# A change to a kernel

A Trainium2 kernel in Tile. Each change is traced through the code before it is run; then its result is given, and at the end why.

## The inputs

From the reference program:

~~~python
D_MODEL = 1024
BATCH = 1
SEQ = 1024
DEPTH = 1
GRID_W = 64
CTX_LEN = 256
N_FOURIER_GROUPS = 4
FOURIER_GROUP_W = 128
FOURIER_W = N_FOURIER_GROUPS * FOURIER_GROUP_W
N_HEADS = 8
QK_NOPE = 64
QK_ROPE = 32
HEAD_QK = QK_NOPE + QK_ROPE
V_DIM = 64
Q_LORA = 256
KV_LORA = 128
MLA_W = N_HEADS * V_DIM
N_BRANCH = 2
D_FF = 4 * D_MODEL
D_IN = FOURIER_W + Q_LORA + KV_LORA + QK_ROPE + N_BRANCH * D_MODEL
ROPE_THETA = 10000.0
Q_BLOCK = 128
EPS = 1e-6
kernel_name = "hybrid_fourier_mla_dit_block"
_drawn_inputs = setup_inputs
def setup_inputs(seed: int = 0) -> dict:
    key = jax.random.key(seed)
    ks = jax.random.split(key, 24)
    D, L = D_MODEL, DEPTH
    def w(k, shape, fan_in, mult=1.0):
        return jax.random.normal(k, shape, jnp.float32) * (mult * fan_in ** -0.5)
    def gain(k, shape):
        return 1.0 + 0.05 * jax.random.normal(k, shape, jnp.float32)
    return {
        "x": jax.random.normal(ks[0], (BATCH, SEQ, D), jnp.float32),
        "c": jax.random.normal(ks[1], (BATCH, D), jnp.float32),
        "ctx": jax.random.normal(ks[2], (BATCH, CTX_LEN, D), jnp.float32),
        "c_ctx": jax.random.normal(ks[3], (D,), jnp.float32),
        "ada_w": w(ks[4], (L, D, 6 * D), D, 0.5),
        "ada_b": 0.02 * jax.random.normal(ks[5], (L, 6 * D), jnp.float32),
        "norm1_g": gain(ks[6], (L, D)),
        "norm2_g": gain(ks[7], (L, D)),
        "w_in": w(ks[8], (L, D, D_IN), D),
        "b_gate": 0.02 * jax.random.normal(ks[9], (L, N_BRANCH * D), jnp.float32),
        "w_fourier": w(ks[10], (L, FOURIER_W, D), FOURIER_W),
        "q_norm_g": gain(ks[11], (L, Q_LORA)),
        "w_qb": w(ks[12], (L, Q_LORA, N_HEADS * HEAD_QK), Q_LORA),
        "kv_norm_g": gain(ks[13], (L, KV_LORA)),
        "w_kvb": w(ks[14], (L, KV_LORA, N_HEADS * (QK_NOPE + V_DIM)), KV_LORA),
        "q_gain": gain(ks[15], (L, HEAD_QK)),
        "k_gain": gain(ks[16], (L, HEAD_QK)),
        "w_mla_o": w(ks[17], (L, MLA_W, D), MLA_W),
        "w_out": w(ks[18], (L, D, D), D),
        "w_up": w(ks[19], (L, D, D_FF), D),
        "w_down": w(ks[20], (L, D_FF, D), D_FF),
    }
def setup_inputs(seed=0):
    import zlib
    import numpy as np
    out = dict(_drawn_inputs(seed))
    spreads = {}
    factors = {'ctx': 8.0,
     'c_ctx': 6.662,
     'norm1_g': 7.972,
     'b_gate': 23.109,
     'q_norm_g': 8.0,
     'w_qb': 3.945,
     'kv_norm_g': 8.0,
     'q_gain': 8.0,
     'k_gain': 8.0,
     'norm2_g': 4.965}
    for name, (base, spread) in spreads.items():
        noise = np.random.default_rng([zlib.crc32(name.encode()), seed]).standard_normal(out[name].shape)
        drawn = base * np.exp(spread * noise) if base else spread * noise
        out[name] = __import__('jax').numpy.asarray(drawn.astype(out[name].dtype))
    for name, factor in factors.items():
        out[name] = (out[name] * factor).astype(out[name].dtype)
    return out
~~~

## The kernel

This version passes the check below. Parts that the changes do not touch are left out, as marked.

~~~python
import math
from contextlib import ExitStack
import concourse.bass as bass
import concourse.tile as tile
from concourse import mybir
from concourse._compat import with_exitstack
from concourse.masks import make_identity
F32 = mybir.dt.float32
F32R = mybir.dt.float32r
F16 = mybir.dt.float16
BF16 = mybir.dt.bfloat16
I32 = mybir.dt.int32
AF = mybir.ActivationFunctionType
ALU = mybir.AluOpType
AX = mybir.AxisListType
P = 128
T = 1024
HF = 512
NC_ = 256
KB = 8
NH = 8
EPS = 1e-6
ADAB, N1G, N2G, BG, QNG, KVNG, QG, KG, KN = 0, 48, 56, 64, 80, 82, 83, 84, 85
LN_PS = 14.0 * math.log(2.0)
@with_exitstack
def hybrid_layer_kernel(ctx, tc, xT, ctxT, cvec, cctx, adaw, smalls, w_in, w_qb, w_kvk, w_kvv, w_fo, w_f64,
                        w_mo, w_out, w_up, w_dn, tab, cch, sch, cpos, spos, alt, out):
    nc = tc.nc
    cst = ctx.enter_context(tc.tile_pool(name="cst", bufs=1))
    heap = ctx.enter_context(tc.tile_pool(name="heap", bufs=1))
    ps = ctx.enter_context(tc.tile_pool(name="ps", bufs=1, space=bass.MemoryType.PSUM))
    dp = ctx.enter_context(tc.tile_pool(name="dp", bufs=1, space=bass.MemoryType.DRAM))
    cnt = [0]
    def nm(s):
        cnt[0] += 1
        return f"{s}{cnt[0]}"
    def U(shape=(P, HF), dt=F32):
        return heap.tile(list(shape), dt, name=nm("u"), tag="u", bufs=56)
    def Tm(shape=(P, HF), dt=F32):
        return heap.tile(list(shape), dt, name=nm("t"), tag="t", bufs=8)
    def AB(shape, dt=F32):
        return heap.tile(list(shape), dt, name=nm("ab"), tag="ab", bufs=5)
    PB = {"p0": 2, "p1": 3, "p2": 2, "p3": 1}
    CYC = ["p0", "p1", "p2", "p0", "p1", "p2", "p1", "p3"]
    cyc = [0]
    def PS(tag=None, shape=(P, HF)):
        if tag is None:
            tag = CYC[cyc[0] % 8]
            cyc[0] += 1
        return ps.tile(list(shape), F32, name=nm("ps"), tag=tag, bufs=PB[tag])
    def D(shape, dt=F32):
        return dp.tile(list(shape), dt, name=nm("d"))
    def f32(ap):
        return ap.bitcast(F32)
    def mm(o, l, r, start, stop):
        nc.tensor.matmul(o, lhsT=l, rhs=r, start=start, stop=stop)
    def mm3(o, trip, start=True, stop=True):
        n = len(trip)
        for i, (lh, ll, rh, rl) in enumerate(trip):
            mm(o, lh, rh, start and i == 0, False)
            mm(o, lh, rl, False, False)
            mm(o, ll, rh, False, stop and i == n - 1)
    def tt(o, a, b, op, eng=None):
        (eng or nc.vector).tensor_tensor(out=o, in0=a, in1=b, op=op)
    def stt(o, a, s, b, op0, op1):
        nc.vector.scalar_tensor_tensor(out=o, in0=a, scalar=s, in1=b, op0=op0, op1=op1)
    def act(o, i, f, **k):
        nc.scalar.activation(out=o, in_=i, func=f, **k)
    def split(src, h, l, eng=None):
        act(h, src, AF.Copy)
        tt(l, src, f32(h), ALU.subtract, eng)
    def wsplit(src, rows=P, cols=T):
        raw = heap.tile([rows, cols], F32, name=nm("wr"), tag="wr", bufs=3)
        nc.sync.dma_start(out=raw, in_=src)
        h = heap.tile([rows, cols], F32R, name=nm("wh"), tag="wh", bufs=4)
        l = heap.tile([rows, cols], F32R, name=nm("wl"), tag="wl", bufs=4)
        split(raw, h, l)
        return h, l
    def rchain(pin, inv, rows, n, mk):
        v = mk((rows, n))
        nc.vector.tensor_scalar(out=v, in0=pin, scalar1=inv, scalar2=EPS, op0=ALU.mult, op1=ALU.add)
        y = mk((rows, n))
        act(y, v, AF.Abs_reciprocal_sqrt)
        s = mk((rows, n))
        act(s, y, AF.Square)
        stt(v, v, -0.5, s, ALU.mult, ALU.mult)
        stt(s, v, 1.5, y, ALU.add, ALU.mult)
        return s
    sm = cst.tile([P, 86], F32, name="sm")
    nc.sync.dma_start(out=sm, in_=smalls)
    ones = cst.tile([P, P], F32, name="ones")
    nc.vector.memset(ones, 1.0)
    onesr = cst.tile([P, P], F32R, name="onesr")
    act(onesr, ones, AF.Copy)
    ident = cst.tile([P, P], F32, name="ident")
    make_identity(nc, ident)
    adam = cst.tile([P, 48], F32, name="adam")
    adac = cst.tile([P, 16], F32, name="adac")
    ax = cst.tile([P, 8], F32, name="ax")
    ac = cst.tile([P, 8], F32, name="ac")
    ax2 = cst.tile([P, 8], F32, name="ax2")
    g1h = cst.tile([P, 8], F32, name="g1h")
    bg2 = cst.tile([P, 16], F32, name="bg2")
    nc.vector.tensor_scalar_mul(out=bg2, in0=sm[:, BG:BG + 16], scalar1=0.5)
    qgs = cst.tile([P, 1], F32, name="qgs")
    nc.vector.tensor_scalar_mul(out=qgs, in0=sm[:, QG:QG + 1], scalar1=96.0 ** -0.5)
    lnps = cst.tile([P, 1], F32, name="lnps")
    nc.vector.memset(lnps, LN_PS)
    selq = cst.tile([P, 15], F32, name="selq")
    nc.vector.memset(selq, 0.0)
    nc.vector.memset(selq[:, 7:8], 1.0)
    selk = cst.tile([P, 14], F32, name="selk")
    nc.vector.memset(selk, 0.0)
    nc.vector.memset(selk[0:64, 6:7], 1.0)
    nc.vector.memset(selk[64:128, 7:8], 1.0)
    tabt = cst.tile([P, T], F32, name="tabt")
    def silu_of(src):
        s = heap.tile([P, T], F32, name=nm("sil"), tag="sil", bufs=1)
        nc.sync.dma_start(out=s, in_=src.broadcast_to([P, T]))
        act(s, s, AF.Silu)
        return s
    def ada(sil, blk, col):
        raw = heap.tile([P, T], F32, name=nm("wr"), tag="wr", bufs=3)
        nc.sync.dma_start(out=raw, in_=adaw[blk])
        junk = Tm((P, T), BF16)
        nc.vector.tensor_tensor_reduce(out=junk, in0=raw, in1=sil, scale=1.0, scalar=sm[:, ADAB + blk:ADAB + blk + 1],
                                       op0=ALU.mult, op1=ALU.add, accum_out=col)
    def stats_mm(o, sqs):
        for i, s in enumerate(sqs):
            mm(o, ones, s, i == 0, i == len(sqs) - 1)
    def modul(xk, a, R, b, h, l, n=HF):
        t = Tm((P, n))
        stt(t, xk, a, R, ALU.mult, ALU.mult)
        act(h, t, AF.Identity, bias=b)
        stt(l, t, b, f32(h), ALU.add, ALU.subtract)
    gate_d = [[D([P, HF]) for _ in range(2)] for _ in range(16)]
    wq_d = [[D([96, HF]) for _ in range(2)] for _ in range(NH)]
    CN = [HF, HF, NC_]
    wk_d = [[D([P, CN[c]]) for c in range(3)] for _ in range(4)]
    kro_d = [D([32, CN[c]]) for c in range(3)]
    rq_d = [D([8, HF]) for _ in range(2)]
    rk_d = [D([8, CN[c]]) for c in range(3)]
    p_d = [D([P, 514]) for _ in range(2)] + [D([4, 514])]
    q_d = [D([P, HF]) for _ in range(2)]
    sil = silu_of(cvec)
    hxh = [[None, None] for _ in range(KB)]
    hxl = [[None, None] for _ in range(KB)]
    def x_stats(half):
        xs = []
        pst = PS("p3")
        for k in range(KB):
            x = U()
            nc.sync.dma_start(out=x, in_=xT[k][:, half * HF:(half + 1) * HF])
            xs.append(x)
            sq = Tm()
            act(sq, x, AF.Square)
            mm(pst, ones, sq, k == 0, k == KB - 1)
        R = rchain(pst, 1.0 / T, P, HF, U)
        return xs, R
    def hx_make(k, half, xs, R):
        h, l = U(dt=F32R), U(dt=F32R)
        modul(xs[k], ax[:, k:k + 1], R, adam[:, k:k + 1], h, l)
        hxh[k][half], hxl[k][half] = h, l
    xs0, R0 = x_stats(0)
    w4 = [wsplit(w_in[b]) for b in range(4)]
    acc4 = [PS(t) for t in ("p0", "p0", "p1", "p1")]
    for k in range(KB):
        ada(sil, 8 + k, adam[:, 8 + k:9 + k])
        stt(ax[:, k:k + 1], adam[:, 8 + k:9 + k], 1.0, sm[:, N1G + k:N1G + k + 1], ALU.add, ALU.mult)
        ada(sil, k, adam[:, k:k + 1])
        hx_make(k, 0, xs0, R0)
        for b in range(4):
            wh, wl = w4[b]
            mm3(acc4[b], [(wh[:, k * P:(k + 1) * P], wl[:, k * P:(k + 1) * P], hxh[k][0], hxl[k][0])],
                k == 0, k == KB - 1)
    nc.sync.dma_start(out=tabt, in_=tab)
    xs1, R1 = x_stats(1)
    for k in range(KB):
        hx_make(k, 1, xs1, R1)
    def blk_mm(o, w, ah, al):
        wh, wl = w
        mm3(o, [(wh[:, k * P:(k + 1) * P], wl[:, k * P:(k + 1) * P], ah[k], al[k]) for k in range(len(ah))])
    hx_h = [[hxh[k][hf] for k in range(KB)] for hf in range(2)]
    hx_l = [[hxl[k][hf] for k in range(KB)] for hf in range(2)]
    kvl_h, kvl_l = [None] * 3, [None] * 3
    ql_h = [[None] * 2, [None] * 2]
    ql_l = [[None] * 2, [None] * 2]
    krsq = [None] * 3
    def kv_evac(pt, c):
        n = CN[c]
        raw = Tm((P, n))
        act(raw, pt[:, :n], AF.Copy)
        sq = Tm((P, n))
        act(sq, raw, AF.Square)
        pst = PS("p3")
        mm(pst[:, :n], ones, sq, True, True)
        R = rchain(pst[:, :n], 1.0 / P, P, n, Tm)
        stt(raw, raw, sm[:, KVNG:KVNG + 1], R, ALU.mult, ALU.mult)
        kvl_h[c], kvl_l[c] = U((P, n), F32R), U((P, n), F32R)
        split(raw, kvl_h[c], kvl_l[c])
    def kr_evac(pt, c):
        n = CN[c]
        sq = U((P, n))
        act(sq[64:96], pt[64:96, :n], AF.Square)
        krsq[c] = sq
        o = Tm((P, n))
        if c < 2:
            t2 = Tm((P, n))
            cs = slice(c * HF, c * HF + n)
            stt(o[64:96], pt[64:96, :n], sm[64:96, KG:KG + 1], tabt[64:96, cs], ALU.mult, ALU.mult)
            stt(t2[64:96], pt[96:128, :n], sm[96:128, KG:KG + 1], tabt[96:128, cs], ALU.mult, ALU.mult)
            tt(o[64:96], o[64:96], t2[64:96], ALU.add)
        else:
            nc.vector.tensor_scalar_mul(out=o[64:96], in0=pt[64:96, :n], scalar1=sm[64:96, KG:KG + 1])
        nc.sync.dma_start(out=kro_d[c], in_=o[64:96])
    def ql_evac(pts, c):
        raws, sqs = [], []
        for p in pts:
            raw = Tm()
            act(raw, p, AF.Copy)
            sq = Tm()
            act(sq, raw, AF.Square)
            raws.append(raw)
            sqs.append(sq)
        pst = PS("p3")
        stats_mm(pst, sqs)
        R = rchain(pst, 1.0 / 256, P, HF, Tm)
        for i in range(2):
            stt(raws[i], raws[i], sm[:, QNG + i:QNG + i + 1], R, ALU.mult, ALU.mult)
            ql_h[c][i], ql_l[c][i] = U(dt=F32R), U(dt=F32R)
            split(raws[i], ql_h[c][i], ql_l[c][i])
    kv_evac(acc4[0], 0)
    kr_evac(acc4[1], 0)
    ql_evac(acc4[2:4], 0)
    acc4 = []
    for b, t in enumerate(("p0", "p0", "p1", "p1")):
        p = PS(t)
        blk_mm(p, w4[b], hx_h[1], hx_l[1])
        acc4.append(p)
    kv_evac(acc4[0], 1)
    kr_evac(acc4[1], 1)
    ql_evac(acc4[2:4], 1)
    ccht = cst.tile([P, 65], F32, name="ccht")
    nc.sync.dma_start(out=ccht, in_=cch)
    scht = cst.tile([P, 64], F32, name="scht")
    nc.sync.dma_start(out=scht, in_=sch)
    Ah, Al = AB((P, 4, 260), F32R), AB((P, 4, 260), F32R)
    Bh, Bl = AB((P, 4, 256), F32R), AB((P, 4, 256), F32R)
    a5 = U((1, 2, 260), F32R)
    gcyc = [0]
    def gtag():
        gcyc[0] += 1
        return ("p0", "p1", "p0", "p1", "p1")[gcyc[0] % 5]
    def f_group(g):
        w = wsplit(w_in[4 + g])
        pts = []
        for hf in (1, 0):
            p = PS(gtag())
            blk_mm(p, w, hx_h[hf], hx_l[hf])
            pts.append(p)
            if hf == 1:
                f1 = Tm()
                act(f1, p, AF.Copy)
        p0 = pts[1]
        fe, fo = Tm(), Tm()
        act(fe[:, 0:1], p0[:, 0:1], AF.Copy)
        nc.gpsimd.memset(fo[:, 0:1], 0.0)
        tt(fe[:, 1:], p0[:, 1:], f1[:, 1:], ALU.add)
        tt(fo[:, 1:], p0[:, 1:], f1[:, 1:], ALU.subtract)
        pa, pb = PS("p2"), PS("p2")
        pav = pa[:, 0:260].rearrange("p (n c) -> p n c", c=65)
        pbv = pb[:, 0:256].rearrange("p (n c) -> p n c", c=64)
        p5 = PS("p3")
        mm(p5[0:1, 0:65], f1[:, 0:1], ccht, True, True)
        for n in range(4):
            mm(pav[:, n], fe[:, n * P:(n + 1) * P], ccht, True, True)
            mm(pbv[:, n], fo[:, n * P:(n + 1) * P], scht, True, True)
        for o, i in ((Ah[:, :, g * 64:(g + 1) * 64], pav[:, :, 0:64]), (Ah[:, :, 256 + g:257 + g], pav[:, :, 64:65]),
                     (Bh[:, :, g * 64:(g + 1) * 64], pbv),
                     (a5[:, 0, g * 64:(g + 1) * 64], p5[0:1, 0:64]), (a5[:, 0, 256 + g:257 + g], p5[0:1, 64:65])):
            act(o, i, AF.Copy)
        for o, i, h in ((Al[:, :, g * 64:(g + 1) * 64], pav[:, :, 0:64], Ah[:, :, g * 64:(g + 1) * 64]),
                        (Al[:, :, 256 + g:257 + g], pav[:, :, 64:65], Ah[:, :, 256 + g:257 + g]),
                        (Bl[:, :, g * 64:(g + 1) * 64], pbv, Bh[:, :, g * 64:(g + 1) * 64]),
                        (a5[:, 1, g * 64:(g + 1) * 64], p5[0:1, 0:64], a5[:, 0, g * 64:(g + 1) * 64]),
                        (a5[:, 1, 256 + g:257 + g], p5[0:1, 64:65], a5[:, 0, 256 + g:257 + g])):
            tt(o, i, f32(h), ALU.subtract)
    def gate(i):
        w = wsplit(w_in[8 + i])
        for hf in range(2):
            p = PS(gtag())
            blk_mm(p, w, hx_h[hf], hx_l[hf])
            g = Tm()
            act(g, p, AF.Tanh, scale=0.5, bias=bg2[:, i:i + 1])
            nc.sync.dma_start(out=gate_d[i][hf], in_=g)
    def dft_c():
        th, tl = [], []
        for n in range(4):
            raw = Tm((P, 514))
            nc.sync.dma_start(out=raw, in_=cpos[n])
            h, l = U((P, 514), F32R), U((P, 514), F32R)
            split(raw, h, l)
            th.append(h)
            tl.append(l)
        raw = Tm((1, 514))
        nc.sync.dma_start(out=raw, in_=alt)
        ar = U((1, 514), F32R)
        act(ar, raw, AF.Copy)
        for m, (lo, hi) in enumerate(((0, 128), (128, 256), (256, 260))):
            M = hi - lo
            s = Tm((M, 514))
            for c0, c1 in ((0, 258), (258, 514)):
                p = PS("p2")
                o = p[0:M, 0:c1 - c0]
                mm3(o, [(Ah[:, n, lo:hi], Al[:, n, lo:hi], th[n][:, c0:c1], tl[n][:, c0:c1]) for n in range(4)],
                    True, False)
                mm(o, a5[:, 0, lo:hi], ar[:, c0:c1], False, False)
                mm(o, a5[:, 1, lo:hi], ar[:, c0:c1], False, True)
                act(s[:, c0:c1], o, AF.Copy)
            nc.sync.dma_start(out=p_d[m], in_=s)
    def dft_s():
        th, tl = [], []
        for n in range(4):
            raw = Tm()
            nc.sync.dma_start(out=raw, in_=spos[n])
            h, l = U((P, HF), F32R), U((P, HF), F32R)
            split(raw, h, l)
            th.append(h)
            tl.append(l)
        for m in range(2):
            p = PS("p2")
            mm3(p, [(Bh[:, n, m * P:(m + 1) * P], Bl[:, n, m * P:(m + 1) * P], th[n], tl[n]) for n in range(4)])
            s = Tm()
            act(s, p, AF.Copy)
            nc.sync.dma_start(out=q_d[m], in_=s)
    def context():
        sc = silu_of(cctx)
        for k in range(KB):
            ada(sc, 8 + k, adac[:, 8 + k:9 + k])
            stt(ac[:, k:k + 1], adac[:, 8 + k:9 + k], 1.0, sm[:, N1G + k:N1G + k + 1], ALU.add, ALU.mult)
            ada(sc, k, adac[:, k:k + 1])
        yield
        cr = []
        pst = PS("p3")
        for j in range(4):
            c = U((P, 2, NC_))
            for i in range(2):
                nc.sync.dma_start(out=c[:, i], in_=ctxT[2 * j + i])
            cr.append(c)
            sq = Tm((P, 2, NC_))
            act(sq, c, AF.Square)
            for i in range(2):
                mm(pst[:, :NC_], ones, sq[:, i], j == 0 and i == 0, j == 3 and i == 1)
        R = rchain(pst[:, :NC_], 1.0 / T, P, NC_, Tm)
        yield
        hch, hcl = [], []
        for j in range(4):
            h, l = U((P, 2, NC_), F32R), U((P, 2, NC_), F32R)
            for i in range(2):
                k = 2 * j + i
                modul(cr[j][:, i], ac[:, k:k + 1], R, adac[:, k:k + 1], h[:, i], l[:, i], NC_)
                hch.append(h[:, i])
                hcl.append(l[:, i])
        for b, ev in ((0, kv_evac), (1, kr_evac)):
            w = wsplit(w_in[b])
            p = PS("p2")
            blk_mm(p[:, :NC_], w, hch, hcl)
            ev(p, 2)
            yield
    VT = [None] * 5
    inv8 = cst.tile([P, 8], F32, name="inv8")
    def kv_prep():
        wv = Tm()
        nc.sync.dma_start(out=wv, in_=w_kvv)
        sq = Tm()
        act(sq, wv, AF.Square, scale=sm[:, KVNG:KVNG + 1])
        s8 = cst.tile([P, 8], F32, name="s8")
        nc.vector.tensor_reduce(out=s8, in_=sq.rearrange("p (h d) -> p h d", d=64), op=ALU.add, axis=AX.X)
        p8 = PS("p3")
        mm(p8[:, 0:8], ones, s8, True, True)
        nc.vector.tensor_scalar(out=s8, in0=p8[:, 0:8], scalar1=float(P), scalar2=1e-30, op0=ALU.mult, op1=ALU.max)
        act(s8, s8, AF.Sqrt)
        nc.vector.tensor_single_scalar(out=inv8.bitcast(I32), in_=s8.bitcast(I32), scalar=0x7F800000,
                                       op=ALU.bitwise_and)
        nc.vector.reciprocal(out=s8, in_=inv8)
        nc.vector.tensor_scalar_mul(out=s8, in0=s8, scalar1=2.0 ** 14)
        nc.vector.tensor_scalar_mul(out=inv8, in0=inv8, scalar1=2.0 ** -14)
        tt(wv.rearrange("p (h d) -> p h d", d=64), wv.rearrange("p (h d) -> p h d", d=64),
           s8.unsqueeze(2).broadcast_to([P, 8, 64]), ALU.mult)
        wvh, wvl = U(dt=F32R), U(dt=F32R)
        split(wv, wvh, wvl)
        wk = Tm()
        nc.sync.dma_start(out=wk, in_=w_kvk)
        wkh, wkl = U(dt=F32R), U(dt=F32R)
        split(wk, wkh, wkl)
        yield
        for j in range(5):
            VT[j] = AB((P, 2, 8, 129), F16)
            nc.gpsimd.memset(VT[j][:, :, :, 64:65], 1.0)
            for i in range(2):
                tb = 2 * j + i
                c, o = tb // 4, (tb % 4) * P
                p = PS("p2")
                mm3(p, [(kvl_h[c][:, o:o + P], kvl_l[c][:, o:o + P], wvh, wvl),])
                pv = p.rearrange("p (h d) -> p h d", d=64)
                act(VT[j][:, i, :, 0:64], pv, AF.Copy)
                tt(VT[j][:, i, :, 65:129], pv, VT[j][:, i, :, 0:64], ALU.subtract)
            yield
        for c in range(3):
            n = CN[c]
            pst = PS("p3")
            mm(pst[0:8, :n], ones[64:96, 0:8], krsq[c][64:96, :], True, False)
            for pr in range(4):
                p = PS("p2")
                mm3(p[:, :n], [(wkh[:, pr * P:(pr + 1) * P], wkl[:, pr * P:(pr + 1) * P], kvl_h[c], kvl_l[c])])
                sq = Tm((P, n))
                act(sq, p[:, :n], AF.Square)
                mm(pst[0:8, :n], selk[:, 6 - 2 * pr:14 - 2 * pr], sq, False, pr == 3)
                w = Tm((P, n))
                nc.vector.tensor_scalar_mul(out=w, in0=p[:, :n], scalar1=sm[:, KN:KN + 1])
                nc.sync.dma_start(out=wk_d[pr][c], in_=w)
                if pr % 2 == 1:
                    yield
            r = rchain(pst[0:8, :n], 1.0 / 96, 8, n, Tm)
            nc.sync.dma_start(out=rk_d[c], in_=r)
    def q_prep():
        wqh, wql = [], []
        for i in range(4):
            raw = Tm()
            nc.sync.dma_start(out=raw, in_=w_qb[i])
            h, l = U(dt=F32R), U(dt=F32R)
            split(raw, h, l)
            wqh.append(h)
            wql.append(l)
        yield
        for c in range(2):
            pst = PS("p3")
            cs = slice(c * HF, (c + 1) * HF)
            for h in range(NH):
                p = PS("p2")
                trip = []
                for kb in range(2):
                    o = (h % 2) * 256 + kb * P
                    trip.append((wqh[h // 2][:, o:o + P], wql[h // 2][:, o:o + P], ql_h[c][kb], ql_l[c][kb]))
                mm3(p, trip)
                sq = Tm()
                act(sq[0:96], p[0:96], AF.Square)
                mm(pst[0:8], selq[0:96, 7 - h:15 - h], sq[0:96], h == 0, h == NH - 1)
                w = Tm()
                stt(w[0:96], p[0:96], qgs[0:96], tabt[0:96, cs], ALU.mult, ALU.mult)
                t2 = Tm()
                stt(t2[64:96], p[96:128], qgs[96:128], tabt[96:128, cs], ALU.mult, ALU.mult)
                tt(w[64:96], w[64:96], t2[64:96], ALU.add, nc.gpsimd)
                nc.sync.dma_start(out=wq_d[h][c], in_=w[0:96])
                if h % 2 == 1:
                    yield
            r = rchain(pst[0:8], 1.0 / 96, 8, HF, Tm)
            nc.sync.dma_start(out=rq_d[c], in_=r)
    def ada_rest():
        s = silu_of(cvec)
        for blk in range(16, 48):
            ada(s, blk, adam[:, blk:blk + 1])
            if blk % 2 == 1:
                yield
        stt(ax2, adam[:, 32:40], 1.0, sm[:, N2G:N2G + 8], ALU.add, ALU.mult)
        nc.vector.tensor_scalar_mul(out=g1h, in0=adam[:, 16:24], scalar1=0.5)
    for g in range(4):
        f_group(g)
    done = [False]
    def chain():
        dft_c()
        yield
        dft_s()
        yield
        yield from context()
        done[0] = True
        yield from kv_prep()
        yield from q_prep()
    cg = chain()
    ag = ada_rest()
    steps = 0
    gi = 0
    for _ in cg:
        steps += 1
        if steps % 2 == 0 and gi < 16:
            gate(gi)
            gi += 1
            if done[0]:
                next(ag, None)
    while gi < 16:
        gate(gi)
        gi += 1
        next(ag, None)
    for _ in ag:
        pass
    khs = [[U((97, CN[c]), F32R) for c in range(3)] for _ in range(2)]
    kls = [[U((96, CN[c]), F32R) for c in range(3)] for _ in range(2)]
    for a in range(2):
        for c in range(3):
            for o in range(0, CN[c], P):
                act(khs[a][c][96:97, o:o + P], ones[96:97, :], AF.Copy)
    qhs = [[None, None] for _ in range(NH)]
    qls = [[None, None] for _ in range(NH)]
    nid = cst.tile([P, P], F32, name="nid")
    nc.vector.tensor_scalar_mul(out=nid, in0=ident, scalar1=-1.0)
    def hats(h):
        kh, kl = khs[h % 2], kls[h % 2]
        for c in range(3):
            n = CN[c]
            w = Tm((96, n))
            nc.sync.dma_start(out=w[0:64], in_=wk_d[h // 2][c][(h % 2) * 64:(h % 2) * 64 + 64, :])
            nc.sync.dma_start(out=w[64:96], in_=kro_d[c])
            r = Tm((96, n))
            nc.sync.dma_start(out=r, in_=rk_d[c][h:h + 1, :].broadcast_to([96, n]))
            tt(w, w, r, ALU.mult, nc.gpsimd)
            act(kh[c][0:96], w, AF.Copy)
            tt(kl[c], w, f32(kh[c][0:96]), ALU.subtract)
            yield
        for c in range(2):
            w = Tm((96, HF))
            nc.sync.dma_start(out=w, in_=wq_d[h][c])
            r = Tm((96, HF))
            nc.sync.dma_start(out=r, in_=rq_d[c][h:h + 1, :].broadcast_to([96, HF]))
            tt(w, w, r, ALU.mult, nc.gpsimd)
            qhs[h][c] = U((97, HF), F32R)
            qls[h][c] = U((96, HF), F32R)
            act(qhs[h][c][0:96], w, AF.Copy)
            tt(qls[h][c], w, f32(qhs[h][c][0:96]), ALU.subtract)
            yield
    def smax(h):
        kh = khs[h % 2]
        for c in range(2):
            mx = cst.tile([P, 4, 3], F32, name="mx", bufs=2)
            for qb in range(4):
                for kc in range(3):
                    n = CN[kc]
                    p = PS("p0")
                    mm(p[:, :n], qhs[h][c][0:96, qb * P:(qb + 1) * P], kh[kc][0:96], True, True)
                    nc.vector.reduce_max(out=mx[:, qb, kc:kc + 1], in_=p[:, :n], axis=AX.X)
                yield
            m4 = cst.tile([P, 4], F32, name="m4", bufs=2)
            nc.vector.reduce_max(out=m4, in_=mx, axis=AX.X)
            dg = U((P, 4, P), F32R)
            tt(dg, nid.unsqueeze(1).broadcast_to([P, 4, P]), m4.unsqueeze(2).broadcast_to([P, 4, P]), ALU.mult)
            p = PS("p3")
            mm(p, onesr, dg.rearrange("p a b -> p (a b)"), True, True)
            act(qhs[h][c][96:97, :], p[96:97, :], AF.Copy)
            yield
    att = [[U() for _ in range(4)] for _ in range(2)]
    attTh = [[None, None] for _ in range(4)]
    attTl = [[None, None] for _ in range(4)]
    ei = [0]
    def attend(h):
        kh, kl = khs[h % 2], kls[h % 2]
        for c in range(2):
            pv = [PS("p2", (P, 2, 256)) for _ in range(2)]
            for kb in range(10):
                kc, o = kb // 4, (kb % 4) * P
                p = PS("p1")
                mm(p, kh[kc][0:97, o:o + P], qhs[h][c][0:97], True, False)
                mm(p, kh[kc][0:96, o:o + P], qls[h][c], False, False)
                mm(p, kl[kc][:, o:o + P], qhs[h][c][0:96], False, True)
                p32 = U()
                act(p32, p, AF.Exp, bias=lnps)
                pp = U((P, 2, HF), F16)
                i = ei[0]
                ei[0] += 1
                if i % 4 == 0:
                    nc.vector.tensor_copy(out=pp[:, 0], in_=p32)
                else:
                    act(pp[:, 0], p, AF.Exp, bias=lnps)
                tt(pp[:, 1], p32, pp[:, 0], ALU.subtract, nc.vector if i % 3 == 0 else nc.gpsimd)
                for qb in range(4):
                    o_ = pv[qb // 2][:, qb % 2]
                    v = VT[kb // 2][:, kb % 2, h]
                    mm(o_[:, 0:129], pp[:, 0, qb * P:(qb + 1) * P], v, kb == 0 and qb % 2 == 0, False)
                    mm(o_[:, 0:65], pp[:, 1, qb * P:(qb + 1) * P], v[:, 0:65], False, kb == 9 and qb % 2 == 1)
                yield
            for j in range(2):
                rs = cst.tile([P, 2, 1], F32, name="rs", bufs=2)
                nc.vector.reciprocal(out=rs, in_=pv[j][:, :, 64:65])
                nc.vector.tensor_scalar_mul(out=rs, in0=rs, scalar1=inv8[:, h:h + 1])
                o12 = Tm((P, 2, 2, 64))
                o1, o2 = o12[:, 0], o12[:, 1]
                tt(o2, pv[j][:, :, 65:129], rs.broadcast_to([P, 2, 64]), ALU.mult)
                tt(o1, pv[j][:, :, 0:64], rs.broadcast_to([P, 2, 64]), ALU.mult)
                for i in range(2):
                    tt(att[c][2 * j + i][:, h * 64:(h + 1) * 64], o1[:, i], o2[:, i], ALU.add, nc.gpsimd)
            yield
    def att_tr(cb):
        for c in range(2):
            p = PS("p3")
            for qb in range(4):
                nc.tensor.transpose(out=p[:, qb * P:(qb + 1) * P], in_=att[c][qb][:, cb * P:(cb + 1) * P],
                                    identity=ident)
            attTh[cb][c] = U(dt=F32R)
            attTl[cb][c] = U(dt=F32R)
            split(p, attTh[cb][c], attTl[cb][c])
    for _ in hats(0):
        pass
    for _ in smax(0):
        pass
    for h in range(NH):
        def sd():
            if h + 1 < NH:
                yield from hats(h + 1)
                yield from smax(h + 1)
        s = sd()
        for i, _ in enumerate(attend(h)):
            if i % 3 != 2:
                next(s, None)
        for _ in s:
            pass
        if h % 2 == 1:
            att_tr(h // 2)
    Ph, Pl, Qh, Ql = [], [], [], []
    for src, M, n, hs, ls in ((p_d[0], P, 514, Ph, Pl), (p_d[1], P, 514, Ph, Pl), (p_d[2], 4, 514, Ph, Pl),
                              (q_d[0], P, HF, Qh, Ql), (q_d[1], P, HF, Qh, Ql)):
        raw = Tm((M, n))
        nc.sync.dma_start(out=raw, in_=src)
        h, l = U((M, n), F32R), U((M, n), F32R)
        split(raw, h, l)
        hs.append(h)
        ls.append(l)
    w64 = wsplit(w_f64, 4, T)
    yh = [[None, None] for _ in range(KB)]
    yl = [[None, None] for _ in range(KB)]
    for dpair in range(4):
        raw = heap.tile([P, 2, 512], F32, name=nm("wr"), tag="wr", bufs=3)
        nc.sync.dma_start(out=raw, in_=w_fo[dpair].rearrange("p (a c) -> p a c", a=2))
        weh = heap.tile([P, 2, 512], F32R, name=nm("wh"), tag="wh", bufs=4)
        wel = heap.tile([P, 2, 512], F32R, name=nm("wl"), tag="wl", bufs=4)
        for i, op in enumerate((ALU.add, ALU.subtract)):
            s = Tm()
            tt(s, raw[:, 0], raw[:, 1], op, nc.gpsimd)
            split(s, weh[:, i], wel[:, i])
        wo = wsplit(w_mo[dpair])
        for dd in range(2):
            d = 2 * dpair + dd
            us = Tm((P, 514))
            for c0, c1 in ((0, 258), (258, 514)):
# ... lines 642 to 644 left out
                for m in range(2):
                    w0 = dd * 256 + m * P
                    trip.append((weh[:, 0, w0:w0 + P], wel[:, 0, w0:w0 + P], Ph[m][:, c0:c1], Pl[m][:, c0:c1]))
                trip.append((w64[0][:, d * P:(d + 1) * P], w64[1][:, d * P:(d + 1) * P], Ph[2][:, c0:c1],
                             Pl[2][:, c0:c1]))
                mm3(o, trip)
# ... lines 651 to 654 left out
            yf = [Tm(), Tm()]
            tt(yf[0], us[:, 0:512], pvv, ALU.subtract)
            tt(yf[1][:, 1:], us[:, 1:512], pvv[:, 1:], ALU.add)
            nc.vector.tensor_copy(out=yf[1][:, 0:1], in_=us[:, 512:513])
# ... lines 659 to 674 left out
    def out_proj(c):
# ... lines 676 to 690 left out
        pst = PS()
        mm(pst, ones, ss, True, True)
        R = rchain(pst, 1.0 / T, P, HF, lambda s: AB(s))
        return R
    def h2_make(c, R):
        for k in range(KB):
            h, l = U(dt=F32R), U(dt=F32R)
            modul(x1[k][c], ax2[:, k:k + 1], R, adam[:, 24 + k:25 + k], h, l)
            h2h[c][k], h2l[c][k] = h, l
    for c in range(2):
        R = out_proj(c)
        h2_make(c, R)
    CH = 4
# ... lines 704 to 730 left out
def _layout(i):
# ... lines 732 to 742 left out
    o["adaw"] = a["ada_w"][0].T.reshape(48, 128, 1024)
    def cols(v):
        return v.reshape(-1, 128).T
    def gcol(g):
        return np.concatenate([g, g[64:][rot]]).reshape(128, 1)
# ... lines 748 to 756 left out
    def tiles(bl):
        return np.stack([b.reshape(-1, 128, b.shape[1]).transpose(1, 0, 2).reshape(128, -1) for b in bl])
    o["w_in"] = tiles(blocks)
# ... lines 760 to 769 left out
    ab = np.stack([wa, wb]).reshape(2, 2, 128, 4, 2, 128)
# ... lines 771 to 779 left out
    col = np.tile(np.arange(64, dtype=f), 16)
    fr = (f(10000.0) ** (-np.arange(8, dtype=f) / f(8))).astype(f)
    ar, acl = row[:, None] * fr[None], col[:, None] * fr[None]
# ... lines 783 to 797 left out
_NAMES = ["xT", "ctxT", "cvec", "cctx", "adaw", "smalls", "w_in", "w_qb", "w_kvk", "w_kvv", "w_fo", "w_f64", "w_mo",
          "w_out", "w_up", "w_dn", "tab", "cch", "sch", "cpos", "spos", "alt"]
def kernel(**inputs):
# ... lines 801 to 808 left out
    for name in _NAMES:
        a = laid[name]
        arrays[f"in_{name}_dram"] = a
        args.append(nc.dram_tensor(f"in_{name}_dram", a.shape, _mybir.dt.from_np(a.dtype), kind="ExternalInput").ap())
    args.append(nc.dram_tensor("out_0_dram", (8, 128, 1024), _mybir.dt.float32, kind="ExternalOutput").ap())
# ... lines 814 to 821 left out
~~~

## The check

Each version is built for the chip and then run in the instruction-level simulator with its race detector on. The run must end, and the outputs must be finite and agree with the reference within bounds. A version can fail by a data race, a semaphore race, a deadlock, NaN or inf, wrong values, a read of memory that it has not written, or a refusal by the build. The simulator fills memory that was never written with NaN and refuses most reads of bytes that still belong to an earlier tile. Tile gives a tile its slot at its first write; tiles of one tag take their slots in the order in which the code first writes them, while other ready work may be reordered; a deadlock over slots is found when the kernel is built.

## Change 1, to the kernel above

~~~diff
--- before.py
+++ after.py
@@ -35,13 +35,13 @@
         cnt[0] += 1
         return f"{s}{cnt[0]}"
     def U(shape=(P, HF), dt=F32):
-        return heap.tile(list(shape), dt, name=nm("u"), tag="u", bufs=56)
+        return heap.tile(list(shape), dt, name=nm("u"), tag="u", bufs=60)
     def Tm(shape=(P, HF), dt=F32):
         return heap.tile(list(shape), dt, name=nm("t"), tag="t", bufs=8)
     def AB(shape, dt=F32):
         return heap.tile(list(shape), dt, name=nm("ab"), tag="ab", bufs=5)
-    PB = {"p0": 2, "p1": 3, "p2": 2, "p3": 1}
-    CYC = ["p0", "p1", "p2", "p0", "p1", "p2", "p1", "p3"]
+    PB = {"p0": 2, "p1": 2, "p2": 2, "p3": 1, "p4": 1}
+    CYC = ["p0", "p1", "p2", "p4", "p0", "p1", "p2", "p3"]
     cyc = [0]
     def PS(tag=None, shape=(P, HF)):
         if tag is None:
@@ -69,12 +69,12 @@
     def split(src, h, l, eng=None):
         act(h, src, AF.Copy)
         tt(l, src, f32(h), ALU.subtract, eng)
-    def wsplit(src, rows=P, cols=T):
-        raw = heap.tile([rows, cols], F32, name=nm("wr"), tag="wr", bufs=3)
+    def wsplit(src, rows=P, cols=T, eng=None):
+        raw = heap.tile([rows, cols], F32, name=nm("wr"), tag="wr", bufs=2)
         nc.sync.dma_start(out=raw, in_=src)
         h = heap.tile([rows, cols], F32R, name=nm("wh"), tag="wh", bufs=4)
         l = heap.tile([rows, cols], F32R, name=nm("wl"), tag="wl", bufs=4)
-        split(raw, h, l)
+        split(raw, h, l, eng)
         return h, l
     def rchain(pin, inv, rows, n, mk):
         v = mk((rows, n))
@@ -113,14 +113,13 @@
     nc.vector.memset(selk, 0.0)
     nc.vector.memset(selk[0:64, 6:7], 1.0)
     nc.vector.memset(selk[64:128, 7:8], 1.0)
-    tabt = cst.tile([P, T], F32, name="tabt")
     def silu_of(src):
         s = heap.tile([P, T], F32, name=nm("sil"), tag="sil", bufs=1)
         nc.sync.dma_start(out=s, in_=src.broadcast_to([P, T]))
         act(s, s, AF.Silu)
         return s
-    def ada(sil, blk, col):
-        raw = heap.tile([P, T], F32, name=nm("wr"), tag="wr", bufs=3)
+    def ada(sil, blk, col, early=False):
+        raw = AB((P, T)) if early else heap.tile([P, T], F32, name=nm("wr"), tag="wr", bufs=2)
         nc.sync.dma_start(out=raw, in_=adaw[blk])
         junk = Tm((P, T), BF16)
         nc.vector.tensor_tensor_reduce(out=junk, in0=raw, in1=sil, scale=1.0, scalar=sm[:, ADAB + blk:ADAB + blk + 1],
@@ -128,9 +127,13 @@
     def stats_mm(o, sqs):
         for i, s in enumerate(sqs):
             mm(o, ones, s, i == 0, i == len(sqs) - 1)
-    def modul(xk, a, R, b, h, l, n=HF):
+    def modul(xk, a, R, b, h, l, n=HF, pool=False):
         t = Tm((P, n))
         stt(t, xk, a, R, ALU.mult, ALU.mult)
+        if pool:
+            act(t, t, AF.Identity, bias=b)
+            split(t, h, l, nc.gpsimd)
+            return
         act(h, t, AF.Identity, bias=b)
         stt(l, t, b, f32(h), ALU.add, ALU.subtract)
     gate_d = [[D([P, HF]) for _ in range(2)] for _ in range(16)]
@@ -145,38 +148,56 @@
     sil = silu_of(cvec)
     hxh = [[None, None] for _ in range(KB)]
     hxl = [[None, None] for _ in range(KB)]
-    def x_stats(half):
-        xs = []
-        pst = PS("p3")
-        for k in range(KB):
-            x = U()
-            nc.sync.dma_start(out=x, in_=xT[k][:, half * HF:(half + 1) * HF])
-            xs.append(x)
-            sq = Tm()
-            act(sq, x, AF.Square)
-            mm(pst, ones, sq, k == 0, k == KB - 1)
-        R = rchain(pst, 1.0 / T, P, HF, U)
-        return xs, R
-    def hx_make(k, half, xs, R):
+    def x_load(half, k):
+        x = U()
+        nc.sync.dma_start(out=x, in_=xT[k][:, half * HF:(half + 1) * HF])
+        return x
+    def x_sq(pst, x, k):
+        sq = Tm()
+        act(sq, x, AF.Square)
+        mm(pst, ones, sq, k == 0, k == KB - 1)
+    def hx_make(k, half, xs, R, pool):
         h, l = U(dt=F32R), U(dt=F32R)
-        modul(xs[k], ax[:, k:k + 1], R, adam[:, k:k + 1], h, l)
+        modul(xs[k], ax[:, k:k + 1], R, adam[:, k:k + 1], h, l, pool=pool)
         hxh[k][half], hxl[k][half] = h, l
-    xs0, R0 = x_stats(0)
-    w4 = [wsplit(w_in[b]) for b in range(4)]
+    def ada1(k):
+        ada(sil, 8 + k, adam[:, 8 + k:9 + k], True)
+        stt(ax[:, k:k + 1], adam[:, 8 + k:9 + k], 1.0, sm[:, N1G + k:N1G + k + 1], ALU.add, ALU.mult)
+        ada(sil, k, adam[:, k:k + 1], True)
+    xs0, xs1 = [], []
+    pst = PS("p3")
+    for k in range(KB):
+        xs0.append(x_load(0, k))
+        x_sq(pst, xs0[k], k)
+        if k % 4 == 3:
+            ada1(k // 4)
+    R0 = rchain(pst, 1.0 / T, P, HF, U)
+    w4 = []
+    for b in range(4):
+        w4.append(wsplit(w_in[b], eng=nc.gpsimd))
     acc4 = [PS(t) for t in ("p0", "p0", "p1", "p1")]
     for k in range(KB):
-        ada(sil, 8 + k, adam[:, 8 + k:9 + k])
-        stt(ax[:, k:k + 1], adam[:, 8 + k:9 + k], 1.0, sm[:, N1G + k:N1G + k + 1], ALU.add, ALU.mult)
-        ada(sil, k, adam[:, k:k + 1])
-        hx_make(k, 0, xs0, R0)
+        if k >= 2:
+            ada1(k)
+        hx_make(k, 0, xs0, R0, True)
         for b in range(4):
             wh, wl = w4[b]
             mm3(acc4[b], [(wh[:, k * P:(k + 1) * P], wl[:, k * P:(k + 1) * P], hxh[k][0], hxl[k][0])],
                 k == 0, k == KB - 1)
-    nc.sync.dma_start(out=tabt, in_=tab)
-    xs1, R1 = x_stats(1)
+        if k >= 2:
+            for j in ([k - 2] if k < 6 else [2 * k - 8, 2 * k - 7]):
+                xs1.append(x_load(1, j))
+    pst = PS("p3")
     for k in range(KB):
-        hx_make(k, 1, xs1, R1)
+        x_sq(pst, xs1[k], k)
+    R1 = rchain(pst, 1.0 / T, P, HF, U)
+    tabt = []
+    for c in range(2):
+        tb = U()
+        nc.sync.dma_start(out=tb, in_=tab[:, c * HF:(c + 1) * HF])
+        tabt.append(tb)
+    for k in range(KB):
+        hx_make(k, 1, xs1, R1, k % 2 == 0)
     def blk_mm(o, w, ah, al):
         wh, wl = w
         mm3(o, [(wh[:, k * P:(k + 1) * P], wl[:, k * P:(k + 1) * P], ah[k], al[k]) for k in range(len(ah))])
@@ -206,9 +227,8 @@
         o = Tm((P, n))
         if c < 2:
             t2 = Tm((P, n))
-            cs = slice(c * HF, c * HF + n)
-            stt(o[64:96], pt[64:96, :n], sm[64:96, KG:KG + 1], tabt[64:96, cs], ALU.mult, ALU.mult)
-            stt(t2[64:96], pt[96:128, :n], sm[96:128, KG:KG + 1], tabt[96:128, cs], ALU.mult, ALU.mult)
+            stt(o[64:96], pt[64:96, :n], sm[64:96, KG:KG + 1], tabt[c][64:96], ALU.mult, ALU.mult)
+            stt(t2[64:96], pt[96:128, :n], sm[96:128, KG:KG + 1], tabt[c][96:128], ALU.mult, ALU.mult)
             tt(o[64:96], o[64:96], t2[64:96], ALU.add)
         else:
             nc.vector.tensor_scalar_mul(out=o[64:96], in0=pt[64:96, :n], scalar1=sm[64:96, KG:KG + 1])
@@ -250,7 +270,7 @@
     gcyc = [0]
     def gtag():
         gcyc[0] += 1
-        return ("p0", "p1", "p0", "p1", "p1")[gcyc[0] % 5]
+        return ("p0", "p1")[gcyc[0] % 2]
     def f_group(g):
         w = wsplit(w_in[4 + g])
         pts = []
@@ -288,7 +308,7 @@
     def gate(i):
         w = wsplit(w_in[8 + i])
         for hf in range(2):
-            p = PS(gtag())
+            p = PS("p4")
             blk_mm(p, w, hx_h[hf], hx_l[hf])
             g = Tm()
             act(g, p, AF.Tanh, scale=0.5, bias=bg2[:, i:i + 1])
@@ -339,7 +359,7 @@
             ada(sc, 8 + k, adac[:, 8 + k:9 + k])
             stt(ac[:, k:k + 1], adac[:, 8 + k:9 + k], 1.0, sm[:, N1G + k:N1G + k + 1], ALU.add, ALU.mult)
             ada(sc, k, adac[:, k:k + 1])
-        yield
+            yield
         cr = []
         pst = PS("p3")
         for j in range(4):
@@ -435,7 +455,6 @@
         yield
         for c in range(2):
             pst = PS("p3")
-            cs = slice(c * HF, (c + 1) * HF)
             for h in range(NH):
                 p = PS("p2")
                 trip = []
@@ -447,9 +466,9 @@
                 act(sq[0:96], p[0:96], AF.Square)
                 mm(pst[0:8], selq[0:96, 7 - h:15 - h], sq[0:96], h == 0, h == NH - 1)
                 w = Tm()
-                stt(w[0:96], p[0:96], qgs[0:96], tabt[0:96, cs], ALU.mult, ALU.mult)
+                stt(w[0:96], p[0:96], qgs[0:96], tabt[c][0:96], ALU.mult, ALU.mult)
                 t2 = Tm()
-                stt(t2[64:96], p[96:128], qgs[96:128], tabt[96:128, cs], ALU.mult, ALU.mult)
+                stt(t2[64:96], p[96:128], qgs[96:128], tabt[c][96:128], ALU.mult, ALU.mult)
                 tt(w[64:96], w[64:96], t2[64:96], ALU.add, nc.gpsimd)
                 nc.sync.dma_start(out=wq_d[h][c], in_=w[0:96])
                 if h % 2 == 1:
@@ -464,34 +483,18 @@
                 yield
         stt(ax2, adam[:, 32:40], 1.0, sm[:, N2G:N2G + 8], ALU.add, ALU.mult)
         nc.vector.tensor_scalar_mul(out=g1h, in0=adam[:, 16:24], scalar1=0.5)
+    cx = context()
     for g in range(4):
         f_group(g)
-    done = [False]
-    def chain():
-        dft_c()
-        yield
-        dft_s()
-        yield
-        yield from context()
-        done[0] = True
-        yield from kv_prep()
-        yield from q_prep()
-    cg = chain()
-    ag = ada_rest()
-    steps = 0
-    gi = 0
-    for _ in cg:
-        steps += 1
-        if steps % 2 == 0 and gi < 16:
-            gate(gi)
-            gi += 1
-            if done[0]:
-                next(ag, None)
-    while gi < 16:
-        gate(gi)
-        gi += 1
-        next(ag, None)
-    for _ in ag:
+        next(cx)
+        next(cx)
+    for _ in cx:
+        pass
+    dft_c()
+    dft_s()
+    for _ in kv_prep():
+        pass
+    for _ in q_prep():
         pass
     khs = [[U((97, CN[c]), F32R) for c in range(3)] for _ in range(2)]
     kls = [[U((96, CN[c]), F32R) for c in range(3)] for _ in range(2)]
@@ -540,13 +543,14 @@
                 yield
             m4 = cst.tile([P, 4], F32, name="m4", bufs=2)
             nc.vector.reduce_max(out=m4, in_=mx, axis=AX.X)
-            dg = U((P, 4, P), F32R)
+            dg = Tm((P, 4, P), F32R)
             tt(dg, nid.unsqueeze(1).broadcast_to([P, 4, P]), m4.unsqueeze(2).broadcast_to([P, 4, P]), ALU.mult)
             p = PS("p3")
             mm(p, onesr, dg.rearrange("p a b -> p (a b)"), True, True)
             act(qhs[h][c][96:97, :], p[96:97, :], AF.Copy)
             yield
-    att = [[U() for _ in range(4)] for _ in range(2)]
+    att = [None, None]
+    at_d = [[D([P, HF]) for _ in range(2)] for _ in range(4)]
     attTh = [[None, None] for _ in range(4)]
     attTl = [[None, None] for _ in range(4)]
     ei = [0]
@@ -554,13 +558,15 @@
         kh, kl = khs[h % 2], kls[h % 2]
         for c in range(2):
             pv = [PS("p2", (P, 2, 256)) for _ in range(2)]
+            if h % 2 == 0:
+                att[c] = U((P, 4, P))
             for kb in range(10):
                 kc, o = kb // 4, (kb % 4) * P
                 p = PS("p1")
                 mm(p, kh[kc][0:97, o:o + P], qhs[h][c][0:97], True, False)
                 mm(p, kh[kc][0:96, o:o + P], qls[h][c], False, False)
                 mm(p, kl[kc][:, o:o + P], qhs[h][c][0:96], False, True)
-                p32 = U()
+                p32 = Tm()
                 act(p32, p, AF.Exp, bias=lnps)
                 pp = U((P, 2, HF), F16)
                 i = ei[0]
@@ -584,18 +590,16 @@
                 o1, o2 = o12[:, 0], o12[:, 1]
                 tt(o2, pv[j][:, :, 65:129], rs.broadcast_to([P, 2, 64]), ALU.mult)
                 tt(o1, pv[j][:, :, 0:64], rs.broadcast_to([P, 2, 64]), ALU.mult)
-                for i in range(2):
-                    tt(att[c][2 * j + i][:, h * 64:(h + 1) * 64], o1[:, i], o2[:, i], ALU.add, nc.gpsimd)
+                tt(att[c][:, 2 * j:2 * j + 2, (h % 2) * 64:(h % 2) * 64 + 64], o1, o2, ALU.add, nc.gpsimd)
             yield
     def att_tr(cb):
         for c in range(2):
             p = PS("p3")
             for qb in range(4):
-                nc.tensor.transpose(out=p[:, qb * P:(qb + 1) * P], in_=att[c][qb][:, cb * P:(cb + 1) * P],
-                                    identity=ident)
-            attTh[cb][c] = U(dt=F32R)
-            attTl[cb][c] = U(dt=F32R)
-            split(p, attTh[cb][c], attTl[cb][c])
+                nc.tensor.transpose(out=p[:, qb * P:(qb + 1) * P], in_=att[c][:, qb, :], identity=ident)
+            o = Tm()
+            nc.vector.tensor_copy(out=o, in_=p)
+            nc.sync.dma_start(out=at_d[cb][c], in_=o)
     for _ in hats(0):
         pass
     for _ in smax(0):
@@ -613,6 +617,16 @@
             pass
         if h % 2 == 1:
             att_tr(h // 2)
+    for i in range(16):
+        gate(i)
+    for _ in ada_rest():
+        pass
+    for cb in range(4):
+        for c in range(2):
+            raw = Tm()
+            nc.sync.dma_start(out=raw, in_=at_d[cb][c])
+            attTh[cb][c], attTl[cb][c] = U(dt=F32R), U(dt=F32R)
+            split(raw, attTh[cb][c], attTl[cb][c])
     Ph, Pl, Qh, Ql = [], [], [], []
     for src, M, n, hs, ls in ((p_d[0], P, 514, Ph, Pl), (p_d[1], P, 514, Ph, Pl), (p_d[2], 4, 514, Ph, Pl),
                               (q_d[0], P, HF, Qh, Ql), (q_d[1], P, HF, Qh, Ql)):
@@ -626,7 +640,7 @@
     yh = [[None, None] for _ in range(KB)]
     yl = [[None, None] for _ in range(KB)]
     for dpair in range(4):
-        raw = heap.tile([P, 2, 512], F32, name=nm("wr"), tag="wr", bufs=3)
+        raw = heap.tile([P, 2, 512], F32, name=nm("wr"), tag="wr", bufs=2)
         nc.sync.dma_start(out=raw, in_=w_fo[dpair].rearrange("p (a c) -> p a c", a=2))
         weh = heap.tile([P, 2, 512], F32R, name=nm("wh"), tag="wh", bufs=4)
         wel = heap.tile([P, 2, 512], F32R, name=nm("wl"), tag="wl", bufs=4)
~~~

### Trace

**Step 1. The hunks in order.**
1. `u` goes from 56 to 60 slots. PSUM becomes p0 2, p1 2, p2 2, p3 1, p4 1, and `CYC` follows.
2. `wsplit` gains `eng`, and `wr` drops from 3 to 2.
3. `tabt` leaves `cst`. `ada` may take its raw tile from `ab`.
4. `modul` gains a `pool` branch.
5. `x_stats` becomes `x_load` and `x_sq`; `ada1` is new; `tabt` becomes two `U` tiles.
6. `kr_evac` and `q_prep` read `tabt[c]`.
7. `gtag` alternates p0 and p1; `gate` takes p4.
8. `context` yields after each `k`. It is started among the `f_group` calls and ends before `dft_c`; kv_prep and q_prep follow.
9. `dg` and `p32` move to tag `t`; `att` becomes two `U` tiles per head pair; `att_tr` writes to DRAM `at_d`.
10. The gates, `ada_rest` and the `at_d` reload come after attention. The `w_fo` raw tile uses `wr` with 2 slots.

**Step 2. Does the space still fit?** The largest `u` tile is `a5`, `(1, 2, 260)` at 4 bytes, 2080 bytes; `t` is 2056; `ab` is 4160.
- u 60 x 2080 = 124800, t 8 x 2056 = 16448, ab 5 x 4160 = 20800.
- wr 8192, wh 16384, wl 16384, sil 4096.
- The printed `cst` tiles come to about 3688.

The sum is 210792, against about 208 KiB (the figure that the Trainium skill gives as usable per partition on this chip). The old version's same sum is 210664: four more `u` slots add 8320, while `tabt` and one `wr` slot give back 8192. The growth is 128 bytes. Tiles in `out_proj` are unseen, but nothing printed goes over the limit.

**Step 3. PSUM.** 2+2+2+1+1 is 8 tiles of one 2 KiB bank each, which is the whole of PSUM. `acc4` takes p0, p0, p1, p1, so two p1 slots suffice, and the evacuations come before the second `acc4`. In `f_group`, one p0 and one p1 are written, copied and freed. `attend` rotates p1 over two slots. `gate` has one p4 bank, with `act` reading it before the next half. These orders close.

**Step 4. Engines and new names.** The `split(..., nc.gpsimd)` calls in `wsplit` and `modul` read `raw`, `t` and `h`, all in SBUF, so GpSimd touches no PSUM. The att add reads `o1` and `o2`, halves of the SBUF tile `o12`. `att_tr` leaves PSUM by `nc.vector.tensor_copy`, then DMA from SBUF. `at_d[cb][c]` is written for cb 0..3 by the odd-head `att_tr` calls, before the reload. `att[c]` has columns 0..63 written by the even head and 64..127 by the odd, so each transpose reads written bytes.

In `modul` with `pool`, the bias is added in place before the split, so the value is the same. `ax` columns 0 and 1 come from `ada1(0)` and `ada1(1)` at k = 3 and 7 of the load loop, the others from `k >= 2`. `xs1` is appended as 0, 1, 2, 3 at k = 2..5, then 4, 5 and 6, 7 at k = 6, 7: eight tiles in order.

**Step 5. Do the context yields line up?** Eight `next(cx)` calls among four `f_group` calls run k = 0..7. The rest of `context`, statistics and both blocks, runs in `for _ in cx`, before `dft_c`. So `kvl_h[2]`, `kvl_l[2]` and `krsq[2]` exist by then. The `sil` tile of `cvec` was last read in `ada1(7)`, so its single slot is free for `cctx`.

**Step 6. Does tag `u` hold enough slots in the early part?** After both halves of `hx_make`, the live tiles are:
- `hxh`, `hxl`: 32.
- `tabt`: 2.
- For c = 0, 1: `kvl` 4, `krsq` 2, `ql` 8.

That is 48, and `a5`, first written in `f_group(0)`, makes 49. In `context`, `cr` adds 4 (53). The j loop adds two and frees one per trip, so j = 0 reaches 55 and j = 3 reaches 58, then 57. `kv_evac(p, 2)` adds 2, giving 59. `krsq[2]` comes after the second `blk_mm`, when the eight `hch`/`hcl` tiles can go. All of this is under 60.

**Step 7. `dft_c`, the next to allocate.** Which tiles are still to be read at its start?
- 32 `hxh`/`hxl`: all read by `blk_mm(p, w, hx_h[hf], hx_l[hf])` in the 16 gates, now after attention.
- 2 `tabt`: read in `q_prep`.
- 6 `kvl` and 3 `krsq`: read in `kv_prep`.
- 8 `ql`: read in `q_prep`.
- 1 `a5`: read in `dft_c`.

The total is 52. The loop over n writes `h, l = U((P, 514), F32R), U((P, 514), F32R)`: n = 0 gives 54, n = 1 gives 56, n = 2 gives 58, n = 3 gives 60. Then `ar = U((1, 514), F32R)` with `act(ar, raw, AF.Copy)` needs a 61st slot.

As a check of the count, the old order had no context tiles yet and no `tabt` in this tag: 32+4+2+8+1 = 47, and 47+9 = 56, exactly the old `bufs=56`. The new order adds 2 `tabt`, 2 `kvl` and 1 `krsq`, five tiles, against four new slots.

**Step 8. Can one of the 60 be released without `ar`?** `th` and `tl` are last read at m = 2, second column range. The m = 0, first-range group contains `mm(o, a5[:, 0, lo:hi], ar[:, c0:c1], False, False)`, and the single p2 tile and `s` of each range depend on it. Two p2 slots let at most a second group start its `mm3`; its `act` into `s` still follows its own `ar` matmuls. So m = 2 cannot finish, nor can `a5` be released.

Could later work run early? `kv_prep` begins with `wv = Tm()`, a `t` tile after `s`, and `s` is first written by `act(s[:, c0:c1], o, AF.Copy)`, which needs `ar`. Its `wvh` and `wkh` are `u` tiles behind `ar`. The `krsq` matmul writes a p3 tile behind `p8`, which needs `s8` from `sq`, a later `t` tile. `q_prep` needs `wqh`, also a later `u` tile.

A gate could load weights and fill p4, but its `g = Tm()` stands behind `s` in tag `t`, so the one p4 bank is not freed and the second half cannot start. Every hx tile is in any case wanted by the last gate. Nothing frees a slot.

**Step 9. Attention and the remaining places.** Reached in isolation, it would be 32 hx + 12 khs/kls + 8 q tiles + 2 att = 54, with room for `pp`. Tag `t` holds short-lived tiles there. `ab` has `Ah..Bl` before `VT`, freed by `dft_s`. No further shortage appears in the printed lines.

**Step 10. Weighing.** Values, engines, banks and new names hold up. The one fault is the request for a 61st live `u` tile in `dft_c`. It follows from program order on every schedule, and every release waits on `ar` itself. The forecast is a slot deadlock found when the kernel is built.

Verdict before the run: it deadlocks (chance of passing: 4 in 100).

### Result

The version deadlocked.

~~~text
DeadlockException: Deadlock detected!
Tile ab441_1607 (needed by I-1608, InstMemset from kernel.py::419) is waiting for a slot of tag 'ab' of pool 'heap' (bufs=5); all of that tag's slots are held by ab263_794, ab264_795, ab265_796, ab266_797, ab438_1593.
Tile ps1514_6280 (needed by I-6281, InstMatmult from kernel.py::56) is waiting for a slot of tag 'p4' of pool 'ps' (bufs=1); all of that tag's slots are held by ps1512_6252.
Tile wr1551_6618 (needed by I-6619, InstDMACopy from kernel.py::74) is waiting for a slot of tag 'wr' of pool 'heap' (bufs=2); all of that tag's slots are held by wr1537_6494, wr1544_6556.
Tile wh1538_6496 (needed by I-6498, InstActivation from kernel.py::68) is waiting for a slot of tag 'wh' of pool 'heap' (bufs=4); all of that tag's slots are held by wh1510_6248, wh1517_6310, wh1524_6372, wh1531_6434.
Tile ps409_1445 (needed by I-1446, InstMatmult from kernel.py::56) is waiting for a slot of tag 'p2' of pool 'ps' (bufs=2); all of that tag's slots are held by ps406_1411, ps407_1427.
Tile u404_1408 (needed by I-1409, InstActivation from kernel.py::68) is waiting for a slot of tag 'u' of pool 'heap' (bufs=60); all of that tag's slots are held by u119_267, u120_268, u122_286, u123_287, u129_314, u130_315, u137_344, u138_345, u145_374, u146_375, u153_404, u154_405, u161_434, u162_435, u170_466, u171_467, u187_522, u188_524, u189_526, u190_527, u192_533, u193_534, u195_539, u196_540, u198_546, u199_547, u201_552, u202_553, u204_559, u205_560, u207_565, u208_566, u210_572, u211_573, u219_593, u220_594, u221_597, u232_625, u233_626, u234_630, u235_631, u246_749, u247_750, u248_7 [cut]
If the tiles on a line above must be live at the same time, raise bufs= for their tag or give some of them another tag.
  line 828, in kernel: with _tile.TileContext(nc) as tc:
~~~

## Trying a fix

Step 7 found this fault: `ar` in `dft_c` is the 61st live `u` tile. The message's u404_1408, at bufs=60, is likely `ar`. The p2 line, ps409 behind ps406 and ps407, matches the unfinished groups of step 8, and the p4, wr and wh lines its stalled gates.

~~~diff
--- before.py
+++ after.py
@@ -325,5 +325,5 @@
         raw = Tm((1, 514))
         nc.sync.dma_start(out=raw, in_=alt)
-        ar = U((1, 514), F32R)
+        ar = Tm((1, 514), F32R)
         act(ar, raw, AF.Copy)
         for m, (lo, hi) in enumerate(((0, 128), (128, 256), (256, 260))):
~~~

With `ar` in tag `t`, `dft_c` peaks at 60 `u` tiles and `dft_s` at 59. `ar` keeps one of eight `t` slots until the last range; the raw and `s` tiles pass through the other seven. Its 2056 bytes equal the tag's largest tile, so space stays the same. Attention counts 54 `u` tiles plus `pp`. The main risk is a second shortage in the left-out lines after attention. Chance of passing: 84 in 100.

The patched version passed the check.

The run confirms that one tile moved to tag `t` is enough, and that the left-out lines after attention hid no shortage; the patched version was not run on a chip. The patch cures the fault for the check: it supplies the missing slot and keeps every hunk of the change. It gives up one of the eight `t` slots for the length of `dft_c`. The run does not measure the counts of 60, 59 and 54, though all three recount from the printed lines.

## Why change 1 failed

The deciding rule is that a tile waits while all slots of its tag are held, as the message shows, and that a slot is freed only after its tile's last use. What protected `dft_c` before was that `context` came after it and `tabt` lay in `cst`, so its peak met the old bound exactly. The new order carries five more tiles into the same burst and adds four slots.

On a chip. The build stops while the instructions are being ordered, so no program exists and nothing reaches a chip.

The trace in hindsight. The forecast was right, and by the real cause. Step 7 decided it, and its counts for both orders recount. Step 2's sums, 210792 and 210664, recount too, as does step 6's peak of 59.

One slip, in step 8: "the single p2 tile and `s` of each range". `s = Tm((M, 514))` stands outside the range loop, so there is one `s` per m, not per range; the conclusion holds.

Step 8 also leaves out the memset of `VT[0]`, which did run ahead into tag `ab`, as the message's `ab` line shows, though it frees no `u` slot. Step 9's finding of no further shortage is borne out by the patched version, which passed.

To carry over. When a change moves the first write of long-lived tiles earlier or their last use later, or moves other tiles into their tag, recount the live tiles at every later burst of allocations in that tag, including a small one-row tile like `ar`, against `bufs`.
